# A change to a kernel

A Trainium2 kernel in raw Bass. Each change is traced through the code before it is run; then its result is given, and at the end why.

## The inputs

From the reference program:

~~~python
D_MODEL = 1024
BATCH = 1
SEQ = 512
DEPTH = 2
N_EVEN = (DEPTH + 1) // 2
N_ODD = DEPTH // 2
EPS = 1e-6
NEG_INF = -1e30
A_GROUPS = 4
A_GROUP_DIM = 128
A_CHUNK = 128
A_WIDTH = A_GROUPS * A_GROUP_DIM
B_HEADS = 8
B_KV_HEADS = 2
B_HEAD_DIM = 64
B_WIDTH = B_HEADS * B_HEAD_DIM
B_KV_WIDTH = B_KV_HEADS * B_HEAD_DIM
CMP_BLOCK = 32
CMP_STRIDE = 16
CMP_HIDDEN = 128
SLC_BLOCK = 64
SLC_TOPK = 16
WINDOW = 512
Q_BLOCK = 128
N_BRANCH = 3
MIX_WIDTH = A_WIDTH + B_WIDTH
EVEN_IN = 2 * A_WIDTH + B_WIDTH + 6 * B_KV_WIDTH + N_BRANCH * B_HEADS
EVEN_SPLITS = [int(c) for c in np.cumsum([A_WIDTH, A_WIDTH, B_WIDTH] + [B_KV_WIDTH] * 6)]
C_HEADS = 8
C_HEAD_DIM = 128
C_WIDTH = C_HEADS * C_HEAD_DIM
C_CHUNK = 64
ODD_IN = 4 * C_WIDTH
P_HEADS = 8
P_QDIM = 256
P_NKEYS = 128
P_TOPK = 16
P_EXPERTS = P_NKEYS * P_NKEYS
P_TOK_BLOCK = 128
kernel_name = "hybrid_gmlp_nsa_hgrn2_peer"
_drawn_inputs = setup_inputs
def setup_inputs(seed: int = 0) -> dict:
    key = jax.random.key(seed)
    ks = jax.random.split(key, 24)
    nrm = lambda k, shape, sc: jax.random.normal(k, shape, jnp.float32) * sc
    gain = lambda k, shape: 1.0 + 0.02 * jax.random.normal(k, shape, jnp.float32)
    return {
        "x": nrm(ks[0], (BATCH, SEQ, D_MODEL), 1.0),
        "norm_mix": gain(ks[1], (DEPTH, D_MODEL)),
        "norm_ffn": gain(ks[2], (DEPTH, D_MODEL)),
        "final_norm": gain(ks[3], (D_MODEL,)),
        "even_w_in": nrm(ks[4], (N_EVEN, D_MODEL, EVEN_IN), D_MODEL ** -0.5),
        "gmlp_ln_w": gain(ks[5], (N_EVEN, A_WIDTH)),
        "gmlp_w_s": nrm(ks[6], (N_EVEN, A_GROUPS, A_CHUNK, A_CHUNK), A_CHUNK ** -0.5),
        "gmlp_b_s": gain(ks[7], (N_EVEN, A_GROUPS, A_CHUNK)),
        "nsa_cmp_pos": nrm(ks[8], (N_EVEN, CMP_BLOCK, B_HEAD_DIM), 0.1),
        "nsa_ck_w1": nrm(ks[9], (N_EVEN, CMP_BLOCK * B_HEAD_DIM, CMP_HIDDEN), (CMP_BLOCK * B_HEAD_DIM) ** -0.5),
        "nsa_ck_w2": nrm(ks[10], (N_EVEN, CMP_HIDDEN, B_HEAD_DIM), CMP_HIDDEN ** -0.5),
        "nsa_cv_w1": nrm(ks[11], (N_EVEN, CMP_BLOCK * B_HEAD_DIM, CMP_HIDDEN), (CMP_BLOCK * B_HEAD_DIM) ** -0.5),
        "nsa_cv_w2": nrm(ks[12], (N_EVEN, CMP_HIDDEN, B_HEAD_DIM), CMP_HIDDEN ** -0.5),
        "even_w_out": nrm(ks[13], (N_EVEN, MIX_WIDTH, D_MODEL), MIX_WIDTH ** -0.5),
        "odd_w_in": nrm(ks[14], (N_ODD, D_MODEL, ODD_IN), D_MODEL ** -0.5),
        "hgrn_lower_bounds": nrm(ks[15], (DEPTH, C_WIDTH), 0.1),
        "hgrn_norm_w": gain(ks[16], (N_ODD, C_WIDTH)),
        "odd_w_out": nrm(ks[17], (N_ODD, C_WIDTH, D_MODEL), C_WIDTH ** -0.5),
        "peer_w_q": nrm(ks[18], (DEPTH, D_MODEL, P_HEADS * P_QDIM), D_MODEL ** -0.5),
        "peer_keys": nrm(ks[19], (DEPTH, P_HEADS, 2, P_NKEYS, P_QDIM // 2), (P_QDIM // 2) ** -0.5),
        "peer_u": nrm(ks[20], (DEPTH, P_EXPERTS, D_MODEL), D_MODEL ** -0.5),
        "peer_v": nrm(ks[21], (DEPTH, P_EXPERTS, D_MODEL), P_HEADS ** -0.5),
    }
def setup_inputs(seed=0):
    import zlib
    import numpy as np
    out = dict(_drawn_inputs(seed))
    spreads = {}
    factors = {'final_norm': 3.001, 'gmlp_ln_w': 2.728, 'hgrn_lower_bounds': 4.699, 'hgrn_norm_w': 3.397}
    for name, (base, spread) in spreads.items():
        noise = np.random.default_rng([zlib.crc32(name.encode()), seed]).standard_normal(out[name].shape)
        drawn = base * np.exp(spread * noise) if base else spread * noise
        out[name] = __import__('jax').numpy.asarray(drawn.astype(out[name].dtype))
    for name, factor in factors.items():
        out[name] = (out[name] * factor).astype(out[name].dtype)
    return out
~~~

## The kernel

This version passes the check below. Parts that the changes do not touch are left out, as marked.

~~~python
import concourse.bass as bass
from concourse import mybir
from contextlib import ExitStack
D_MODEL = 1024
SEQ = 512
DEPTH = 2
P = 128
TB = SEQ // P
KC = D_MODEL // P
EPS = 1e-6
NEG = -1e30
A_GROUPS = 4
# ... lines 13 to 21 left out
P_HEADS = 8
TOPK = 16
NKEYS = 128
ROW = 2 * D_MODEL
NBUF = 8
HALF = 2 * P
BLOCK = P_HEADS * TOPK
PHASE = 2 * BLOCK
SLOTS = DEPTH * TB * BLOCK
ALL_UNITS = SLOTS // TOPK
SLAB = (KC + 1) * HALF
WIDE = HALF + CMP_STRIDE
UNITS = 16
ATT = 102
HEADS_AT, HEAD_PACE = 20, 19
EVEN_AT = (-1000, 0)
# ... lines 38 to 44 left out
        self.sem = sem
    def at(self, n):
        return n + 1
class Chain:
    def __init__(self, eng, sem):
        self.eng, self.sem, self.n = eng, sem, 0
# ... lines 51 to 59 left out
    def reset(self):
        self.eng.sem_clear(self.sem)
        self.n = 0
def build(nc, x, wcol_mix, w_ffn, w_fin, w_even, ln_w, ws_t, b_s, pos, ck1, ck2, cv1, cv2, w_out_e,
# ... lines 64 to 70 left out
    with ExitStack() as ctx:
# ... lines 72 to 75 left out
        def event(name):
            return Event(sem(name))
# ... lines 78 to 98 left out
        RA = sb("region_a", [P, 18784])
        RG = sb("region_g", [P, NBUF * ROW])
        RH = sb("region_h", [P, 4 * D_MODEL])
        RC = sb("region_c", [P, 5632])
        X = sb("x_res", [P, TB + 1, D_MODEL])
        ident_t = sb("ident", [P, P])
        ident = ident_t[:]
# ... lines 106 to 113 left out
        PS = ctx.enter_context(nc.psum_tensor("ps", [P, 8, 512], fp32))
# ... lines 115 to 117 left out
        hTh = ta(KC, HALF)
        headT = ta(C_HEADS, HALF)
        qTs = ta(2, HALF)
        dots = ta(2 * TOPK)
        gact = ta(2 * TOPK)
        wts = ta(2 * TOPK)
# ... lines 124 to 157 left out
        to = taker(RA, over)
# ... lines 159 to 172 left out
        gath = carve(RG, 0, NBUF, ROW)
# ... lines 174 to 183 left out
        ring = tp(2 * P_HEADS, 2 * P)
# ... lines 185 to 208 left out
        lb_raw, lb_sig, masks_built = event("lb_raw"), event("lb_sig"), event("masks_built")
        n_ss, n_rs, n_xn, n_xT, n_hT = (event(n) for n in ("n_ss", "n_rs", "n_xn", "n_xT", "n_hT"))
        k_half, f_half, f_done, f_out, g_done, g_out = (event(n) for n in ("k_half", "f_half", "f_done", "f_out", "g_done", "g_out"))
        pos_set, hid_zero, c_half, hid_done, hid_out, cmp_done, cmp_out = (
            event(n) for n in ("pos_set", "hid_zero", "c_half", "hid_done", "hid_out", "cmp_done", "cmp_out"))
        cs_done, cz_ready, ce_ready, pc_ready = (event(n) for n in ("cs_done", "cz_ready", "ce_ready", "pc_ready"))
        v_half, v_done, v_out, u_half, u_done, u_out = (
            event(n) for n in ("v_half", "v_done", "v_out", "u_half", "u_done", "u_out"))
        ln_ss, ln_rs, ln_done, mix_done, a_ready, aT_done, aT_out = (
            event(n) for n in ("ln_ss", "ln_rs", "ln_done", "mix_done", "a_ready", "aT_done", "aT_out"))
        sc_done, z_ready, p_ready, coef_ready, ps_ready, pT_done, pT_out = (
            event(n) for n in ("sc_done", "z_ready", "p_ready", "coef_ready", "ps_ready", "pT_done", "pT_out"))
# ... lines 221 to 226 stand in the diff
            event(n) for n in ("qf_done", "ig_done", "sig_ready", "qg_free", "fg_ready", "lf_ready", "dd_ready",
                               "e_ready"))
        ke_ready, qe_ready, kd_ready, lv_done, lv_out, kdT_done, kdT_out, kv_done, s_ready = (
            event(n) for n in ("ke_ready", "qe_ready", "kd_ready", "lv_done", "lv_out", "kdT_done", "kdT_out",
                               "kv_done", "s_ready"))
        o_done, oss_ready, og_ready, ogT_done, ogT_out, pw_done, res_out = (
            event(n) for n in ("o_done", "oss_ready", "og_ready", "ogT_done", "ogT_out", "pw_done", "res_out"))
        pw_used = event("pw_used")
        routed, gexp_in, gexp_out = event("routed"), event("gexp_in"), event("gexp_out")
        dots_ready, w_ready, scaled_row = event("dots_ready"), event("w_ready"), event("scaled_row")
        slot_done, vd_done = event("slot_done"), event("vd_done")
        acc_out, f_ss, fin_done = event("acc_out"), event("f_ss"), event("fin_done")
        sumT_out, sum_back = event("sumT_out"), event("sum_back")
        gathered = [sem(f"gathered{i}") for i in range(NBUF)]
# ... lines 241 to 248 left out
            return ap.unsqueeze(len(shape)).broadcast_to(shape + [n])
        def bmid(ap, n):
            return ap.unsqueeze(1).broadcast_to([ap.shape[0], n, ap.shape[1]])
# ... lines 252 to 264 stand in the diff
                return 4 + bank if bank < 2 else bank
            return bank if o == 0 and bank < 2 else 2 + bank
        def rows_bank(job, t):
            return 6 if t or job > 1 else 4 * job
        def on_dve(s):
            return s % TOPK in (ATTENDED_ROWS if s in ATTENDED else DVE_ROWS[s // PHASE])
# ... lines 271 to 285 left out
        class Threads:
            def __init__(self, *gens):
                self.gens = [[next(g), g] for g in gens]
            def run(self, tick):
                while True:
                    due = [t for t in self.gens if t[0] is not None and t[0] <= tick]
                    if not due:
                        return
# ... lines 294 to 304 stand in the diff
        def even_slabs(q):
            out_ = [(("F", q, i), ((k_half, q), (f_done, 4 * q + 1), (f_half, q), (f_done, 4 * q + 3))[i])
                    for i in range(4)]
# ... lines 308 to 310 left out
            out_ += [(("U", q, i), ((u_half, q), (u_done, 2 * q + 1))[i]) for i in range(2)]
            return out_ + output_slabs(q)
        def output_slabs(o):
            return [(("O", o, j), (pw_used, 3 * o + j) if j < 3 else (pw_done, 4 * o + 3)) for j in range(4)]
        def routing_slabs(job, pair):
            n = P_HEADS * job + 2 * pair + 1
            return [(("R", job, pair, 0), (r_q, n)), (("R", job, pair, 1), (r_sc, n))]
        def odd_slabs(q):
            return [(("H", q, h, half_), (ig_done, C_HEADS * q + h)) for h in range(C_HEADS) for half_ in range(2)]
        first_order = even_slabs(0)
        F0, F1, F2, F3, G_, C0, C1, V0, V1, U0, U1, O0, O1, O2, O3 = even_slabs(1)
        R0 = [routing_slabs(0, pair) for pair in range(4)]
        order_ = [(*R0[0][0], 0), (*R0[0][1], 1), (*F0, 2), (*F1, 3), (*R0[1][0], 0), (*R0[1][1], 1), (*F2, 2),
# ... lines 324 to 326 left out
        for job in range(1, 4):
# ... lines 328 to 331 left out
            routes = [e for pair in range(4) for e in routing_slabs(job, pair)]
            order_ += [(*e, 4 if i % 4 == 2 else (place + i % 4 - i % 4 // 3) % 3) for i, e in enumerate(routes)]
        order_ = [(name, slot, user) for name, user, slot in order_]
        first_at = {name: i for i, (name, _) in enumerate(first_order)}
        slab_at = {name: i for i, (name, _, _) in enumerate(order_)}
# ... lines 337 to 345 left out
        def slab_of(*name):
            if name in first_at:
                return first_slabs[first_at[name] % 7]
            return slabs[order_[slab_at[name]][1]]
        def slab_there(eng, *name):
            if name in first_at:
                i = first_at[name]
                eng.wait_ge(first_in[i % 7], 16 * (i // 7 + 1))
            else:
                i = slab_at[name]
                eng.wait_ge(slab_in[order_[i][1]], slab_level[i])
        @block.sync
        def _(sp):
# ... lines 359 to 361 left out
            def dram_of(name):
# ... lines 363 to 379 left out
                _, job, pair, half_ = name
                return w_q[job // 2][:, 4 * half_:4 * half_ + 4, pair * 512:(pair + 1) * 512]
            def load(dst, name, there):
# ... lines 383 to 388 left out
                if name[0] == "R":
                    _, job, pair, half_ = name
# ... lines 391 to 443 left out
            sp.wait_ge(r_sc.sem, r_sc.at(4 * P_HEADS - 1))
# ... lines 445 to 450 left out
        def _(pool):
# ... lines 452 to 543 left out
            def mixers():
                yield from even_pieces(0)
                yield from even_pieces(1)
                yield from level_masks()
                for q in range(2):
                    yield from odd_pieces(q)
                yield from final_pieces()
            def routings():
# ... lines 552 to 571 stand in the diff
            a = nc.scalar
            link = Chain(act, act_chain)
            def even_pieces(q):
                t0 = EVEN_AT[q]
                if q == 0:
# ... lines 577 to 584 left out
                    for t in range(2):
                        yield t0 + 6 * t + 3
                        act.wait_ge(n_rs.sem, n_rs.at(t))
                        a.activation(XNr[2 - t], X[:, t, :], ACT.Copy, scale=est[:, t, 2:3]).then_inc(n_xn.sem, 1)
                spare = XNr[2]
                for t in range(2 * q):
# ... lines 591 to 597 left out
                    a.activation(spare, X[:, 2 * q + t, :], ACT.Copy, scale=est[:, t, 2:3]).then_inc(n_xn.sem, 1)
                for i in range(4):
# ... lines 600 to 608 left out
                    else:
                        bank = (6, 2)[i - 2]
# ... lines 611 to 634 left out
                a.activation(vcmp[:], PS[0:N_CMP, 7, 192:192 + 2 * HD], ACT.Copy).then_inc(cmp_out.sem, 1)
# ... lines 636 to 665 left out
            def gated_out(q, t):
                n = 2 * q + t
                act.wait_ge(aT_done.sem, aT_done.at(n))
                a.activation(headT[:, 0:4, t * P:(t + 1) * P], v3(PS[:, 7 - t, :], 4), ACT.Copy).then_inc(aT_out.sem, 1)
# ... lines 670 to 677 left out
            def scaled(q, u):
# ... lines 679 to 681 left out
                for br in range(2):
                    last = a.activation(zs[:, par, br, 0:nk], zs[:, par, br, 0:nk], ACT.Copy, scale=coef[:, par, br:br + 1])
                last.then_inc(ps_ready.sem, 1)
            def probabilities_out(q, u, br):
# ... lines 686 to 689 left out
                last = a.activation(pT[:, br, 0:nt, u % 2 * P:(u % 2 + 1) * P], v3(PS[:, 6, 0:nt * P], nt), ACT.Copy)
                last.then_inc(pT_out.sem, 1)
                if br == 1 and u % 2 == 1:
# ... lines 693 to 699 stand in the diff
            def transposed_rows(job, t):
                act.wait_ge(r_xT.sem, r_xT.at(2 * job + t))
                bank = rows_bank(job, t)
                a.activation(hTh[:, :, t * P:(t + 1) * P], PS[:, bank:bank + 2, :].rearrange("p a (b c) -> p (a b) c", b=4),
                             ACT.Copy).then_inc(r_hT.sem, 1)
            def routing_pieces(job):
                t0 = NORM_TICK[job]
                b0 = 2 * job
                for t in range(2):
                    yield t0 + NORM_GAP[job] * t
                    if job > 1 and t:
                        transposed_rows(job, 0)
# ... lines 712 to 734 stand in the diff
                a.activation(headT[:, h, :], PS[:, 7, HALF:2 * HALF], ACT.Copy, scale=hgcol[:, h:h + 1]
                             ).then_inc(ogT_out.sem, 1)
            def odd_pieces(q):
                s0 = PHASE * (q + 1)
                for t in range(2):
# ... lines 740 to 747 left out
                    a.activation(spare, X[:, 2 * q + t, :], ACT.Copy, scale=mst[:, t, 2:3]).then_inc(m_xn.sem, 1)
                for h in range(C_HEADS):
# ... lines 750 to 777 left out
                    a.activation(kdT, PS[:, 6, 0:HALF], ACT.Copy).then_inc(kdT_out.sem, 1)
# ... lines 779 to 791 left out
            def routings():
                for job in range(4):
                    yield from routing_pieces(job)
            def soft(n):
                act.wait_ge(gexp_in.sem, gexp_in.at(n))
                a.activation(gexp, best, ACT.Exp, bias=gstat[:, 0:1], accum_out=gstat[:, 1:2]).then_inc(gexp_out.sem, 1)
            def weigh(s):
                n, k = s // TOPK, s % TOPK
                c = (n % 2) * TOPK + k
# ... lines 801 to 804 left out
                i = a.activation(wts[:, c:c + 1], gact[:, c:c + 1], ACT.Copy, scale=gate[:, n % 2, k:k + 1])
                if on_dve(s):
                    i.then_inc(w_ready.sem, 1)
# ... lines 808 to 814 stand in the diff
                        if s == BLOCK * TURNED.stop:
                            act.wait_ge(sum_back.sem, sum_back.at(len(TURNED) - 1))
                        a.activation(diag[:, pe_n(s) % NBUF, :], ident, ACT.Copy, scale=wts[:, c:c + 1]
                                     ).then_inc(scaled_row.sem, 1)
            def final_squares(b):
                act.wait_ge(acc_out.sem, acc_out.at(TB + b))
                a.activation(headT.rearrange("p a b -> p (a b)")[:, 0:D_MODEL], X[:, b, :], ACT.Square, scale=1.0 / 32,
# ... lines 822 to 834 stand in the diff
                    final_squares(FINAL_SLOTS.index(s))
                if s % TOPK == TOPK - 1:
                    link.reset()
            threads.run(SLOTS)
            final_squares(TB - 1)
        @block.vector
        def _(dve):
            v = nc.vector
            link = Chain(dve, dve_chain)
            def even_pieces(q):
                t0 = EVEN_AT[q]
# ... lines 846 to 850 left out
                for t in range(2):
# ... lines 852 to 855 left out
                    v.tensor_tensor(hTe[:, :, t * P:(t + 1) * P], src.rearrange("p a (b c) -> p (a b) c", b=4),
                                    bc(wcol[:, 0, :], P), ALU.mult).then_inc(n_hT.sem, 1)
# ... lines 858 to 889 left out
                v.tensor_tensor(pc3, pc3, bc(csum[:], N_CMP), ALU.mult).then_inc(pc_ready.sem, 1)
                for t in range(2):
# ... lines 892 to 900 left out
                    v.tensor_reduce(mt, v3(gsq, 4), AXX, ALU.add).then_inc(ln_ss.sem, 1)
# ... lines 902 to 904 left out
                    v.tensor_tensor(v3(gvt, 4), v3(gvt, 4), bc(lnr[:, t, :], P), ALU.mult).then_inc(ln_done.sem, 1)
                for t in range(2):
# ... lines 907 to 910 left out
                    for gr in range(A_GROUPS):
                        cols = slice(gr * P, (gr + 1) * P)
                        last = v.scalar_tensor_tensor(gu[:, t, cols], PS[:, 7 - t, cols], bs_sb[:, gr:gr + 1], gu[:, t, cols],
                                                      ALU.add, ALU.mult)
                    last.then_inc(a_ready.sem, 1)
                for step in range(2, 4 * UNITS + 2, 2):
                    yield t0 + ATT + step
                    if step % 4 == 0:
# ... lines 919 to 924 stand in the diff
                nk = (2 * q + t + 1) * P
                dve.wait_ge(sc_done.sem, sc_done.at(n))
                after(dve, pT_done, 2 * (n - 2) + 1)
                z = zs[:, par, :, 0:nk]
                link(v.scalar_tensor_tensor(z, bmid(alibi[:, SEQ - nk:SEQ], 2), slope8(head_of(e, 2 * pair + c)),
                                            PS[:, 2:4, 0:nk], ALU.mult, ALU.add))
                link(v.tensor_reduce(nmax[:, par, :], z, AXX, ALU.max))
                v.tensor_scalar(nmax[:, par, :], nmax[:, par, :], -0.125, None, ALU.mult).then_inc(z_ready.sem, 1)
            def coefficients(q, u):
                n, par = UNITS * q + u, u % 2
                pair, t, e, c = unit(u)
                h = head_of(e, 2 * pair + c)
                dve.wait_ge(p_ready.sem, p_ready.at(n))
                link(v.reciprocal(coef[:, par, :], sums[:, par, :]))
                v.tensor_tensor(coef[:, par, :], coef[:, par, :], gates[:, 2 * q + t, 3 * h + 1:3 * h + 3], ALU.mult
                                ).then_inc(coef_ready.sem, 1)
            def added_out(o, bank):
                dve.wait_ge(pw_done.sem, pw_done.at(4 * o + bank))
                xs = X[:, 2 * (o % 2) + bank // 2, bank % 2 * 512:(bank % 2 + 1) * 512]
                v.tensor_tensor(xs, xs, PS[:, out_bank(o, bank), :], ALU.add).then_inc(res_out.sem, 1)
            def normed_rows(job, t):
# ... lines 946 to 948 left out
                v.scalar_tensor_tensor(XNr[b % 3], X[:, b % TB, :], rst[:, t, 1:2], wrow, ALU.mult, ALU.mult
                                       ).then_inc(r_xn.sem, 1)
            def routing_pieces(job):
# ... lines 952 to 957 stand in the diff
                b_ = bb.rearrange(halves, h=2, l=l)
                d_ = D[:, lev, :].rearrange(halves, h=2, l=l)
# ... lines 960 to 962 left out
            def queries_decayed(lev):
                l = 1 << lev
                d_ = D[:, lev, :].rearrange(halves, h=2, l=l)[:, :, 1, :]
                return v.tensor_tensor(d_, qs.rearrange(halves, h=2, l=l)[:, :, 1, :], d_, ALU.mult)
            def levels_out(n, pair):
                dve.wait_ge(lv_done.sem, lv_done.at(4 * n + pair))
                if pair:
                    after(dve, lv_out, 4 * n + pair - 1)
                if n == 0 and pair == 0:
                    dve.wait_ge(masks_built.sem, masks_built.at(0))
                for lev in (2 * pair, 2 * pair + 1):
# ... lines 974 to 976 left out
            def odd_pieces(q):
                s0 = PHASE * (q + 1)
                for t in range(2):
                    yield s0 + 6 * t + 5
                    dve.wait_ge(m_xT.sem, m_xT.at(2 * q + t))
                    v.tensor_tensor(hTh[:, :, t * P:(t + 1) * P], PS[:, 6:8, :].rearrange("p a (b c) -> p (a b) c", b=4),
                                    bc(wcol[:, 1, :], P), ALU.mult).then_inc(m_hT.sem, 1)
# ... lines 984 to 987 left out
                for h in range(C_HEADS):
# ... lines 989 to 995 left out
                    v.scalar_tensor_tensor(gs, gs, 1.0, gi[:, :, P:2 * P], ALU.add, ALU.mult).then_inc(qg_free.sem, 1)
# ... lines 997 to 1018 left out
                    v.tensor_tensor(qd, qs, eb, ALU.mult).then_inc(kd_ready.sem, 1)
# ... lines 1020 to 1029 left out
                    first, second = PS[:, 6, HALF:HALF + P], PS[:, 6, HALF + P:2 * HALF]
# ... lines 1031 to 1034 left out
                    else:
                        v.scalar_tensor_tensor(S0, carry[:, h, :], eb[:, P - 1:P], first, ALU.mult, ALU.add
# ... lines 1037 to 1040 left out
                    for t in range(2):
                        cols = slice(t * P, (t + 1) * P)
                        i = v.scalar_tensor_tensor(ob[:, cols], PS[:, 7, cols], ost[:, t:t + 1],
                                                   gsb[:, h % 2, cols],
                                                   ALU.mult, ALU.mult)
                    i.then_inc(og_ready.sem, 1)
                for bank in range(4):
                    yield head_tick(q, 7) + 26 + bank
                    added_out(2 + q, bank)
# ... lines 1050 to 1056 stand in the diff
                    yield from odd_pieces(q)
            def routings():
# ... lines 1059 to 1065 stand in the diff
                    link.need(m[p])
                    i = v.max_index(itop[:, p, 0:8], vtop[:, p, 0:8], s[:, p, :])
                link(i)
            def others(n):
                s = v3(ring[:, n % 16, :], 2)
# ... lines 1071 to 1087 left out
            def best_2():
                link(v.max(best[:, 8:16], cand2))
                link.mark(v.max_index(bpos[:, 8:16], best[:, 8:16], cand2))
                v.tensor_scalar(gstat[:, 0:1], best[:, 0:1], -1.0, None, ALU.mult).then_inc(gexp_in.sem, 1)
# ... lines 1092 to 1101 left out
            def gates_of(n):
# ... lines 1103 to 1110 left out
                v.tensor_scalar(gate[:, e, :], gexp, gstat[:, 2:3], None, ALU.mult).then_inc(routed.sem, 1)
            def early_ranking(n, step):
                if n >= ALL_UNITS:
                    return
                if step == 0:
                    first_best(n)
                if step == 1:
                    others(n)
                if step == 2:
                    second_best(n)
                if step == 3:
                    indices_as_floats()
            def late_ranking(n, step):
                if n >= ALL_UNITS:
                    return
                if step == 0:
                    sums_of_pairs()
                if step == 1:
                    best_1()
                if step == 2:
                    best_2()
                if step == 3:
                    places()
                if step in (4, 5):
# ... lines 1135 to 1145 stand in the diff
                n, k = s // TOPK, s % TOPK
# ... lines 1147 to 1153 stand in the diff
                v.tensor_copy(v3(sumT, 2), PS[:, 0:2, :]).then_inc(sumT_out.sem, 1)
            def block_out(b):
                if b in TURNED:
                    dve.wait_ge(sum_back.sem, sum_back.at(TURNED.index(b)))
# ... lines 1158 to 1160 left out
                xb = v3(X[:, b % TB, :], 2)
                v.tensor_tensor(xb, xb, PS[:, 0:2, :], ALU.add).then_inc(acc_out.sem, 1)
            def final_norm(b):
                dve.wait_ge(f_rs.sem, f_rs.at(b))
                dve.wait_ge(fin_in, 16)
                v.scalar_tensor_tensor(X[:, b, :], X[:, b, :], final_rstd[:, b:b + 1], wfin, ALU.mult, ALU.mult
# ... lines 1167 to 1179 stand in the diff
            for s in range(SLOTS):
                n, k = s // TOPK, s % TOPK
                dot_product(s)
                if s >= 2 and on_dve(s - 2):
                    row_added(s - 2)
                if s % BLOCK == 1 and s // BLOCK - 1 in TURNED:
# ... lines 1186 to 1192 stand in the diff
                threads.run(s)
                if s - 3 in FINAL_SLOTS:
                    final_norm(FINAL_SLOTS.index(s - 3))
                if k == TOPK - 1:
                    link.need(link.n)
                    link.reset()
            threads.run(SLOTS)
# ... lines 1200 to 1202 left out
        def _(pe):
            t = nc.tensor
            def even_pieces(q):
                t0 = EVEN_AT[q]
                for r in range(2):
                    yield t0 + 6 * r + 3
                    pe.wait_ge(n_xn.sem, n_xn.at(2 * q + r))
                    if q:
                        pe.wait_ge(r_hT.sem, r_hT.at(1))
# ... lines 1212 to 1214 left out
                for half_ in range(2):
                    W = slab_of("F", q, half_)[:, 0:KC * HALF].rearrange("p (c n) -> p c n", n=2 * HALF)
# ... lines 1217 to 1229 left out
                for half_ in range(2):
                    W = slab_of("F", q, 2 + half_)[:, 0:KC * HALF].rearrange("p (c n) -> p c n", n=2 * HALF)
# ... lines 1232 to 1243 left out
                W = slab_of("G", q)[:, 0:KC * 280].rearrange("p (c n) -> p c n", n=280)
# ... lines 1245 to 1254 left out
                for kv in range(2):
                    W = slab_of("C", q, kv)
# ... lines 1257 to 1335 left out
            def value_channels(q, i, part):
                slab_there(pe, "V", q, i)
                W = slab_of("V", q, i)[:, 0:KC * HALF].rearrange("p (c n) -> p c n", n=2 * HALF)
# ... lines 1339 to 1347 left out
            def gate_channels(q, i, part):
                slab_there(pe, "U", q, i)
                W = slab_of("U", q, i)[:, 0:KC * HALF].rearrange("p (c n) -> p c n", n=2 * HALF)
# ... lines 1351 to 1376 left out
            def scores(q, u):
                n = UNITS * q + u
                pair, r, e, c = unit(u)
# ... lines 1380 to 1399 left out
            def compressed_transposes(q, u):
                n = UNITS * q + u
                pair, r, e, _ = unit(u)
# ... lines 1403 to 1409 left out
            def values(q, u):
                n = UNITS * q + u
                pair, r, e, _ = unit(u)
# ... lines 1413 to 1415 left out
                if e == 0:
                    after(pe, pv_out, n // 4 - 1)
# ... lines 1418 to 1422 left out
            def row_transposes(src, done, bank=6):
                for c in range(KC):
                    i = t.transpose(PS[:, bank + c // 4, (c % 4) * P:(c % 4 + 1) * P], src[:, c * P:(c + 1) * P], ident)
# ... lines 1426 to 1432 stand in the diff
                    elif job > 1 and r:
                        pe.wait_ge(r_hT.sem, r_hT.at(2 * job))
                    elif job < 2:
                        pe.wait_ge(pv_out.sem, pv_out.at(4 * job + 3))
# ... lines 1437 to 1474 stand in the diff
                if part in (0, 2):
                    slab_there(pe, "H", q, h, part // 2)
# ... lines 1477 to 1481 left out
                for c in (2 * (part % 4), 2 * (part % 4) + 1):
                    if part < 8:
                        i = t.matmul(PS[:, 2, o * HALF:(o + 1) * HALF], W[:, c % 4, o * P:(o + 1) * P], hTh[:, c, :],
                                     start=c == 0, stop=c == KC - 1)
                    else:
                        i = t.matmul(PS[:, 3, o * HALF:(o + 1) * HALF], hTh[:, c, o * P:(o + 1) * P],
                                     W[:, c % 4, HALF:2 * HALF], start=c == 0, stop=c == KC - 1)
# ... lines 1489 to 1492 left out
            def output_piece(o, j, bank):
                slab_there(pe, "O", o, j)
                W = slab_of("O", o, j)[:, 0:2 * D_MODEL].rearrange("p (c n) -> p c n", n=D_MODEL)
                if o >= 2:
                    q = o - 2
                    pe.wait_ge(ogT_out.sem, ogT_out.at(C_HEADS * q + 2 * j + 1))
                    if bank < 2:
                        pe.wait_ge(qg_free.sem, qg_free.at(C_HEADS * q + 7))
                    else:
                        pe.wait_ge(lv_out.sem, lv_out.at(4 * (C_HEADS * q + 7) + bank))
                else:
# ... lines 1504 to 1510 stand in the diff
                        pe.wait_ge(scored.sem, scored.at(P_HEADS - 1))
                r, half_ = bank // 2, bank % 2
                for c in (2 * j, 2 * j + 1):
                    i = t.matmul(PS[:, out_bank(o, bank), :], headT[:, c, r * P:(r + 1) * P],
                                 W[:, c % 2, half_ * 512:(half_ + 1) * 512], start=c == 0, stop=c == C_HEADS - 1)
                if j == 3:
                    i.then_inc(pw_done.sem, 1)
                elif bank == 3:
                    i.then_inc(pw_used.sem, 1)
            def level_pair(q, n, pair):
                if n == C_HEADS * q and pair < 2:
                    pe.wait_ge(scored.sem, scored.at(P_HEADS * (q + 2) - 1))
                after(pe, lv_out, 4 * n + pair - 2)
                pe.wait_ge(ke_ready.sem, ke_ready.at(4 * n + pair))
                pe.wait_ge(qe_ready.sem, qe_ready.at(2 * n + pair // 2))
# ... lines 1526 to 1532 left out
            def odd_pieces(q):
                s0 = PHASE * (q + 1)
                for r in range(2):
                    yield s0 + 6 * r + 3
                    pe.wait_ge(m_xn.sem, m_xn.at(2 * q + r))
                    pe.wait_ge(r_hT.sem, r_hT.at(2 * (q + 1) + 1))
# ... lines 1539 to 1597 left out
            def mixers():
                for q in range(2):
                    yield from even_pieces(q)
                for q in range(2):
                    yield from odd_pieces(q)
            def routings():
                for job in range(4):
                    yield from routing_pieces(job)
            def row_product(s):
                b = s // BLOCK
                first = all(on_dve(r) for r in range(b * BLOCK, s))
                last = all(on_dve(r) for r in range(s + 1, (b + 1) * BLOCK))
                if first and b:
                    if b - 1 in TURNED:
                        sums_turned(b - 1)
                    after(pe, acc_out, b - 1)
                pe.wait_ge(scaled_row.sem, scaled_row.at(pe_n(s)))
# ... lines 1615 to 1627 stand in the diff
                pe.wait_ge(sumT_out.sem, sumT_out.at(TURNED.index(b)))
                for c in range(KC):
                    i = t.transpose(PS[:, c // 4, c % 4 * P:(c % 4 + 1) * P], sumT[:, c * P:(c + 1) * P], ident)
                i.then_inc(sum_back.sem, 1)
            pe.wait_ge(half_set, 1)
            threads = Threads(mixers(), routings())
            threads.run(-1)
            for s in range(SLOTS):
                threads.run(s)
                if not on_dve(s):
                    row_product(s)
            threads.run(SLOTS)
# ... lines 1640 to 1695 left out
~~~

## The check

Each version is built for the chip and then run in the instruction-level simulator with its race detector on. The run must end, and the outputs must be finite and agree with the reference within bounds. A version can fail by a data race, a semaphore race, a deadlock, NaN or inf, wrong values, a read of memory that it has not written, or a refusal by the build. The simulator fills memory that was never written with NaN and refuses most reads of bytes that still belong to an earlier tile. The race detector takes semaphore waits and drains, with what follows from them, as order. Queue order serves between TensorE's matmuls and transposes, except in the row-tile case below; on another engine it does not order a compute instruction's write after an earlier compute instruction's read, whatever the distance. It also counts as data races, when nothing orders them, two engines on one PSUM bank and 32-partition quadrant, reads included; two matmuls from different row tiles of one tiling mode into one bank and quadrant; and two Pool instructions in which different Q7 cores both read or both write the same 16 partitions, the cores being counted from each operand's start partition. A wait on an engine's compute instruction covers its earlier compute instructions. Most reads of SBUF or PSUM bytes last written under another tensor's name are refused, padding included.

## Change 1, to the kernel above

~~~diff
--- before.py
+++ after.py
@@ -221,6 +221,7 @@
         pcT_done, pcT_out, pv_done, pv_out = (event(n) for n in ("pcT_done", "pcT_out", "pv_done", "pv_out"))
         r_ss, r_xn, r_xT, r_hT, r_q, r_qo, r_sc, scored, ranked = (
             event(n) for n in ("r_ss", "r_xn", "r_xT", "r_hT", "r_q", "r_qo", "r_sc", "scored", "ranked"))
+        e_q, e_qo, e_sc, e_scored = (event(n) for n in ("e_q", "e_qo", "e_sc", "e_scored"))
         r_rs, o_rs, f_rs = event("r_rs"), event("o_rs"), event("f_rs")
         m_ss, m_rs, m_xn, m_xT, m_hT = (event(n) for n in ("m_ss", "m_rs", "m_xn", "m_xT", "m_hT"))
         qf_done, ig_done, sig_ready, qg_free, fg_ready, lf_ready, dd_ready, e_ready = (
@@ -252,13 +253,13 @@
         def v3(ap, a):
             return ap.rearrange("p (a b) -> p a b", a=a)
         def unit(u):
-            return u // 8, u // 4 % 2, u // 2 % 2, u % 2
+            return u // 4 % 2, u // 8, u // 2 % 2, u % 2
         def head_of(e, c):
             return 4 * e + c
         def slope8(h):
             return 8.0 * 2.0 ** -(h + 1)
         FIRST_OUT = {8: (0, 0), 10: (0, 1), 12: (0, 2), 14: (0, 3), 16: (1, 0), 18: (1, 1), 20: (1, 2), 24: (1, 3),
-                     28: (2, 0), 32: (2, 1), 44: (2, 2), 48: (2, 3), 58: (3, 0), 60: (3, 1)}
+                     28: (2, 0), 32: (2, 1), 40: (3, 0), 42: (3, 1), 58: (2, 2), 62: (2, 3)}
         SECOND_OUT = {14: (0, 0), 18: (0, 1), 22: (1, 0), 26: (1, 1), 34: (2, 0), 38: (2, 1), 58: (3, 0), 60: (3, 1)}
         def out_bank(o, bank):
             if o == 1:
@@ -294,11 +295,17 @@
                     first = min(due, key=lambda t: t[0])
                     first[0] = next(first[1], None)
         NORM_AT = HEADS_AT + 7 * HEAD_PACE + 30
-        NORM_TICK = (EVEN_AT[0] + ATT + 69, ATT + 70, PHASE + NORM_AT, 2 * PHASE + NORM_AT)
-        NORM_GAP = (6, 12, 4, 4)
+        EARLY = EVEN_AT[0] + ATT
+        NORM_TICK = (EARLY + 47, ATT + 70, PHASE + NORM_AT, 2 * PHASE + NORM_AT)
+        NORM_GAP = (28, 12, 4, 4)
+        FIRST_HEADS = (1, 0, 2, 3, 4, 5, 6, 7)
+        FREE_ROWS = 5
+        UNIT_1 = {2: (0,), 3: (1,), 4: (2, 3), 5: (4,), 6: (5,), 7: (6,), 8: (7,), 9: (8, 9), 10: (10,)}
+        def head_at(job, place_):
+            return place_ if job else FIRST_HEADS[place_]
         def route_tick(job, h):
             if job == 0:
-                return (-90, -60, 2, 14, 32, 44, 62, 74)[h]
+                return (-60, 0, 5, 14, 32, 44, 62, 74)[h]
             return NORM_TICK[job] + (22 if job == 1 else 9) + 7 * h - h % 2
         def head_tick(q, h):
             return PHASE * (q + 1) + HEADS_AT + HEAD_PACE * h
@@ -552,20 +559,24 @@
                 for job in range(4):
                     yield from routing_pieces(job)
             threads = Threads(mixers(), routings())
-            threads.run(-80)
-            pool.wait_ge(pw_done.sem, pw_done.at(3))
-            link.reset()
+            threads.run(EARLY + 60)
+            pool.wait_ge(pw_used.sem, pw_used.at(1))
             for s in range(SLOTS):
                 n, k = s // TOPK, s % TOPK
+                if s == FREE_ROWS:
+                    threads.run(-80)
+                    pool.wait_ge(pw_done.sem, pw_done.at(3))
+                    link.reset()
                 if k == 0:
                     pool.wait_ge(routed.sem, routed.at(n))
                 row_freed(pool, s - NBUF)
                 c = (n % 2) * TOPK + k
                 g.indirect_dma_start(
-                    out=gath[:, s % NBUF, :], out_offset=None, in_=uv[s // (2 * PHASE)],
+                    out=gath[:, (s + 1) % NBUF, :], out_offset=None, in_=uv[s // (2 * PHASE)],
                     in_offset=bass.IndirectOffsetOnAxis(ap=experts[:, c:c + 1], axis=0),
-                ).then_inc(gathered[s % NBUF], 16)
-                threads.run(s - NBUF)
+                ).then_inc(gathered[(s + 1) % NBUF], 16)
+                if s >= FREE_ROWS:
+                    threads.run(s - NBUF)
             threads.run(SLOTS)
         @block.scalar
         def _(act):
@@ -693,7 +704,7 @@
                     act.wait_ge(pcT_done.sem, pcT_done.at(n // 2))
                     a.activation(pcT, PS[0:N_CMP, 7, HALF:2 * HALF], ACT.Copy).then_inc(pcT_out.sem, 1)
             def heads_out(q, group):
-                pair, t = group // 2, group % 2
+                t, pair = group // 2, group % 2
                 act.wait_ge(pv_done.sem, pv_done.at(8 * q + 2 * group + 1))
                 a.activation(headT[:, 4 + 2 * pair:6 + 2 * pair, t * P:(t + 1) * P], v3(PS[:, 7, 0:HALF], 2), ACT.Copy
                              ).then_inc(pv_out.sem, 1)
@@ -712,23 +723,37 @@
                     act.wait_ge(res_out.sem, res_out.at(4 * job + (3 if job > 1 else 2 * t + 1)))
                     a.activation(XNr[(b0 + t) % 3], X[:, (b0 + t) % TB, :], ACT.Square, scale=1.0 / 32,
                                  accum_out=rst[:, t, 0:1]).then_inc(r_ss.sem, 1)
-                if job < 2:
-                    if job:
-                        act.wait_ge(pw_done.sem, pw_done.at(7))
+                    if job == 0 and t == 0:
+                        yield from first_head_out()
+                if job == 1:
+                    act.wait_ge(pw_done.sem, pw_done.at(7))
                     transposed_rows(job, 0)
-                yield t0 + NORM_GAP[job] + (2, 7, 4, 4)[job]
+                yield t0 + NORM_GAP[job] + (3, 7, 4, 4)[job]
                 transposed_rows(job, 1)
-                for h in range(P_HEADS):
-                    n = P_HEADS * job + h
-                    yield route_tick(job, h) + 5
+                for i in range(P_HEADS):
+                    n, h = P_HEADS * job + i, head_at(job, i)
+                    t1 = 1 if job == 0 and h == 0 else 0
+                    yield route_tick(job, i) + 5
                     act.wait_ge(r_q.sem, r_q.at(n))
                     after(act, r_sc, n - 1)
-                    a.activation(qTs, v3(PS[:, 4, :], 2), ACT.Copy).then_inc(r_qo.sem, 1)
-                    yield route_tick(job, h) + 7
+                    a.activation(qTs[:, :, t1 * P:HALF], v3(PS[:, 4, :], 2)[:, :, t1 * P:HALF], ACT.Copy
+                                 ).then_inc(r_qo.sem, 1)
+                    yield route_tick(job, i) + 7
                     act.wait_ge(r_sc.sem, r_sc.at(n))
                     after(act, ranked, 16 * (job - 1) + 8 + h)
-                    a.activation(ring.rearrange("p (t h) s -> p t h s", t=2)[:, :, h, :], v3(PS[:, 5, :], 2),
-                                 ACT.Copy).then_inc(scored.sem, 1)
+                    a.activation(ring.rearrange("p (t h) s -> p t h s", t=2)[:, t1:2, h, :],
+                                 v3(PS[:, 5, :], 2)[:, t1:2, :], ACT.Copy).then_inc(scored.sem, 1)
+            def first_head_out():
+                yield EARLY + 51.5
+                transposed_rows(0, 0)
+                yield EARLY + 56.5
+                act.wait_ge(e_q.sem, e_q.at(0))
+                a.activation(qTs[:, :, 0:P], v3(PS[:, 0, 0:HALF], 2), ACT.Copy).then_inc(e_qo.sem, 1)
+                yield EARLY + 59
+                act.wait_ge(e_sc.sem, e_sc.at(0))
+                a.activation(ring[:, 0, :], PS[:, 1, 0:HALF], ACT.Copy).then_inc(e_scored.sem, 1)
+                yield EARLY + 66
+                soft(0)
             def head_out(q, h):
                 n = C_HEADS * q + h
                 act.wait_ge(ogT_done.sem, ogT_done.at(n))
@@ -808,7 +833,7 @@
                 else:
                     link(i)
                     if s // BLOCK in TURNED:
-                        v_ = gath[:, s % NBUF, D_MODEL:ROW]
+                        v_ = gath[:, (s + 1) % NBUF, D_MODEL:ROW]
                         a.activation(v_, v_, ACT.Copy, scale=wts[:, c:c + 1]).then_inc(scaled_row.sem, 1)
                     else:
                         after(act, slot_done, pe_n(s) - NBUF)
@@ -822,13 +847,11 @@
                              accum_out=final_ss[:, b:b + 1]).then_inc(f_ss.sem, 1)
             act.wait_ge(half_set, 1)
             threads = Threads(mixers(), routings())
-            threads.run(-80)
-            soft(0)
             threads.run(-1)
             link.reset()
             for s in range(SLOTS):
                 weigh(s)
-                if s % TOPK == 3 and s // TOPK + 1 < ALL_UNITS:
+                if s == (s // TOPK) * TOPK + (3 if s > TOPK else 8) and s // TOPK + 1 < ALL_UNITS:
                     soft(s // TOPK + 1)
                 threads.run(s)
                 if s in FINAL_SLOTS:
@@ -919,6 +942,9 @@
                         coefficients(q, step // 4 - 1)
                     else:
                         biased(q, step // 4)
+                    if q == 0 and step == 46:
+                        added_out(0, 0)
+                        added_out(0, 1)
             def biased(q, u):
                 n, par = UNITS * q + u, u % 2
                 pair, t, e, c = unit(u)
@@ -952,6 +978,10 @@
                 for t in range(2):
                     yield NORM_TICK[job] + NORM_GAP[job] * t + 2 + 3 * (job == 1)
                     normed_rows(job, t)
+                    if job == 0 and t == 0:
+                        for step, d in enumerate((60.2, 60.4, 62.2, 62.4, 64.2, 64.4, 64.6, 66.2, 66.3, 66.4, 66.5)):
+                            yield EARLY + d
+                            ranking(0, step)
             halves = "p (b h l) -> p b h l"
             def distance(lev):
                 l = 1 << lev
@@ -1050,7 +1080,7 @@
             def mixers():
                 for q in range(2):
                     yield from even_pieces(q)
-                    for bank in range(4):
+                    for bank in range(0 if q else 2, 4):
                         yield EVEN_AT[q] + ATT + (65 if bank < 2 else 76 if q else 72) + bank
                         added_out(q, bank)
                 for q in range(2):
@@ -1059,7 +1089,11 @@
                 for job in range(4):
                     yield from routing_pieces(job)
             def first_best(n):
-                dve.wait_ge(scored.sem, scored.at(P_HEADS * (n // 16) + n % P_HEADS))
+                if n:
+                    at = n % P_HEADS if n > 15 else FIRST_HEADS.index(n % P_HEADS)
+                    dve.wait_ge(scored.sem, scored.at(P_HEADS * (n // 16) + at))
+                else:
+                    dve.wait_ge(e_scored.sem, e_scored.at(0))
                 s = v3(ring[:, n % 16, :], 2)
                 m = [link.mark(v.max(vtop[:, p, 0:8], s[:, p, :])) for p in range(2)]
                 for p in range(2):
@@ -1135,11 +1169,16 @@
                     looked_up(step - 4)
                 if step == 6:
                     gates_of(n)
+            def ranking(n, step):
+                if step < 4:
+                    early_ranking(n, step)
+                else:
+                    late_ranking(n, step - 4)
             def dot_product(s):
                 n, k = s // TOPK, s % TOPK
                 c = (n % 2) * TOPK + k
-                dve.wait_ge(gathered[s % NBUF], 16 * (s // NBUF + 1))
-                u_ = gath[:, s % NBUF, 0:D_MODEL]
+                dve.wait_ge(gathered[(s + 1) % NBUF], 16 * (s // NBUF + 1))
+                u_ = gath[:, (s + 1) % NBUF, 0:D_MODEL]
                 v.tensor_tensor_reduce(out=u_, in0=u_, in1=XNr[n // P_HEADS % 3], scale=1.0, scalar=0.0, op0=ALU.mult,
                                        op1=ALU.add, accum_out=dots[:, c:c + 1]).then_inc(dots_ready.sem, 1)
             def row_added(s):
@@ -1147,7 +1186,7 @@
                 c, xb = (n % 2) * TOPK + k, X[:, n // P_HEADS % TB, :]
                 dve.wait_ge(w_ready.sem, w_ready.at(dve_n(s)))
                 after(dve, vd_done, dve_n(s) - 1)
-                v.scalar_tensor_tensor(xb, gath[:, s % NBUF, D_MODEL:ROW], wts[:, c:c + 1], xb, ALU.mult, ALU.add
+                v.scalar_tensor_tensor(xb, gath[:, (s + 1) % NBUF, D_MODEL:ROW], wts[:, c:c + 1], xb, ALU.mult, ALU.add
                                        ).then_inc(vd_done.sem, 1)
             def sums_out(b):
                 after(dve, slot_done, pe_n(BLOCK * (b + 1) - 1))
@@ -1167,13 +1206,6 @@
                                        ).then_inc(fin_done.sem, 1)
             dve.wait_ge(half_set, 1)
             threads = Threads(mixers(), routings())
-            threads.run(-80)
-            for step in range(4):
-                early_ranking(0, step)
-            for step in range(7):
-                late_ranking(0, step)
-            for step in range(4):
-                early_ranking(1, step)
             threads.run(-1)
             link.need(link.n)
             link.reset()
@@ -1186,7 +1218,10 @@
                     sums_out(s // BLOCK - 1)
                 if s > BLOCK and s % BLOCK == (2 if s // BLOCK - 1 in TURNED else 1):
                     block_out(s // BLOCK - 1)
-                if k < 7:
+                if n == 0:
+                    for step in UNIT_1.get(k, ()):
+                        ranking(1, step)
+                elif k < 7:
                     late_ranking(n + 1, k)
                 if k >= 12:
                     early_ranking(n + 2, k - 12)
@@ -1426,7 +1461,7 @@
                 i.then_inc(done.sem, 1)
             def routing_pieces(job):
                 for r in range(2):
-                    yield NORM_TICK[job] + (NORM_GAP[job] * r + 2 + 4 * (job == 1) if job else 6 + 3 * r)
+                    yield NORM_TICK[job] + NORM_GAP[job] * r + (3.5, 6, 2, 2)[job]
                     pe.wait_ge(r_xn.sem, r_xn.at(2 * job + r))
                     if job < 2 and r == 0:
                         pe.wait_ge(res_out.sem, res_out.at(4 * job + 1))
@@ -1437,38 +1472,61 @@
                     else:
                         pe.wait_ge(ogT_out.sem, ogT_out.at(C_HEADS * (job - 2) + 7))
                     row_transposes(XNr[(2 * job + r) % 3], r_xT, rows_bank(job, r))
-                for h in range(P_HEADS):
-                    n = P_HEADS * job + h
+                    if job == 0 and r == 0:
+                        yield from first_head()
+                for at in range(P_HEADS):
+                    n, h = P_HEADS * job + at, head_at(job, at)
+                    t1 = 1 if job == 0 and h == 0 else 0
                     W = [slab_of("R", job, h // 2, half_)[:, 0:KC * HALF].rearrange("p (c n) -> p c n", n=2 * HALF)
                          for half_ in range(2)]
                     K = slab_of("R", job, h // 2, h % 2)[:, KC * HALF:SLAB]
                     for part in range(4):
-                        yield route_tick(job, h) + part
+                        yield route_tick(job, at) + part
                         if part < 2:
                             slab_there(pe, "R", job, h // 2, part)
                         if part == 0:
                             pe.wait_ge(r_hT.sem, r_hT.at(2 * job + 1))
-                            if h:
+                            if at:
                                 after(pe, r_qo, n - 1)
                             else:
                                 pe.wait_ge(res_out.sem, res_out.at(4 * job + 2))
                         p = part // 2
                         for c in range(4 * (part % 2), 4 * (part % 2) + 4):
-                            i = t.matmul(PS[:, 4, p * HALF:(p + 1) * HALF], W[c // 4][:, c % 4, h % 2 * HALF + p * P:h % 2 * HALF + (p + 1) * P],
-                                         hTh[:, c, :], start=c == 0, stop=c == KC - 1)
+                            i = t.matmul(PS[:, 4, p * HALF + t1 * P:(p + 1) * HALF],
+                                         W[c // 4][:, c % 4, h % 2 * HALF + p * P:h % 2 * HALF + (p + 1) * P],
+                                         hTh[:, c, t1 * P:HALF], start=c == 0, stop=c == KC - 1)
                     i.then_inc(r_q.sem, 1)
-                    yield route_tick(job, h) + 5
+                    yield route_tick(job, at) + 5
                     pe.wait_ge(r_qo.sem, r_qo.at(n))
-                    if h:
+                    if at:
                         after(pe, scored, n - 1)
                     else:
                         pe.wait_ge(res_out.sem, res_out.at(4 * job + 3))
-                    for r in range(2):
+                    for r in range(t1, 2):
                         for p in range(2):
                             i = t.matmul(PS[:, 5, r * HALF + p * P:r * HALF + (p + 1) * P],
                                          qTs[:, p, r * P:(r + 1) * P], K[:, p * P:(p + 1) * P],
                                          start=True, stop=True)
                     i.then_inc(r_sc.sem, 1)
+            def first_head():
+                W = [slab_of("R", 0, 0, half_)[:, 0:KC * HALF].rearrange("p (c n) -> p c n", n=2 * HALF)
+                     for half_ in range(2)]
+                K = slab_of("R", 0, 0, 0)[:, KC * HALF:SLAB]
+                for p in range(2):
+                    yield EARLY + (52.5, 55)[p]
+                    slab_there(pe, "R", 0, 0, 0)
+                    slab_there(pe, "R", 0, 0, 1)
+                    pe.wait_ge(r_hT.sem, r_hT.at(0))
+                    for c in range(KC):
+                        i = t.matmul(PS[:, 0, p * P:(p + 1) * P], W[c // 4][:, c % 4, p * P:(p + 1) * P],
+                                     hTh[:, c, 0:P], start=c == 0, stop=c == KC - 1)
+                i.then_inc(e_q.sem, 1)
+                yield EARLY + 57
+                pe.wait_ge(e_qo.sem, e_qo.at(0))
+                for p in range(2):
+                    i = t.matmul(PS[:, 1, p * P:(p + 1) * P], qTs[:, p, 0:P], K[:, p * P:(p + 1) * P],
+                                 start=True, stop=True)
+                i.then_inc(e_sc.sem, 1)
             def projections(q, h, part):
                 n = C_HEADS * q + h
                 W = slab_of("H", q, h, part % 4 // 2)[:, 0:KC * 256].rearrange("p (c n) -> p c n", n=512)
@@ -1504,7 +1562,7 @@
                     if j < 2:
                         pe.wait_ge(aT_out.sem, aT_out.at(2 * o + 1))
                     else:
-                        pe.wait_ge(pv_out.sem, pv_out.at(4 * o + 2 * (j - 2) + bank // 2))
+                        pe.wait_ge(pv_out.sem, pv_out.at(4 * o + 2 * (bank // 2) + j - 2))
                     if o and bank >= 2:
                         pe.wait_ge(z_ready.sem, z_ready.at(2 * UNITS - 1))
                     elif o:
@@ -1615,13 +1673,13 @@
                 if b not in TURNED:
                     for j in range(2):
                         i = t.matmul(PS[:, j, :], diag[:, pe_n(s) % NBUF, :],
-                                     gath[:, s % NBUF, D_MODEL + j * 512:D_MODEL + (j + 1) * 512], start=first,
+                                     gath[:, (s + 1) % NBUF, D_MODEL + j * 512:D_MODEL + (j + 1) * 512], start=first,
                                      stop=last)
                     i.then_inc(slot_done.sem, 1)
                     return
                 for c in range(KC):
                     i = t.matmul(PS[:, c // 4, c % 4 * P:(c % 4 + 1) * P],
-                                 gath[:, s % NBUF, D_MODEL + c * P:D_MODEL + (c + 1) * P], ident,
+                                 gath[:, (s + 1) % NBUF, D_MODEL + c * P:D_MODEL + (c + 1) * P], ident,
                                  start=first and c % 4 == 0, stop=last, is_transpose=True, skip_group_check=True)
                 i.then_inc(slot_done.sem, 1)
             def sums_turned(b):
~~~

### Trace

1. Hunks in order.
 - New events `e_q`, `e_qo`, `e_sc`, `e_scored`.
 - `unit` runs t outermost, and `FIRST_OUT` is re-timed.
 - `NORM_TICK[0]` becomes EARLY+47 with gap 28. `FIRST_HEADS = (1, 0, 2, ...)`, `FREE_ROWS`, `UNIT_1` and `head_at` are added. `route_tick` of job 0 changes.
 - Pool: five gathers go ahead after `pw_used.at(1)`; the row buffer is `(s + 1) % NBUF`.
 - ACT: `heads_out` group order, routing by place, `first_head_out` (PS 0 and 1, `qTs`, `ring[:, 0, :]`), the new `v_` slot, and `soft(0)` and `soft(1)` moved.
 - DVE: `added_out(0, 0)` and `(0, 1)` at step 46, ranking of unit 0 spread over ticks, `first_best` waits, `UNIT_1`, new row slots.
 - PE: transpose ticks, routing by place with `t1`, `first_head`, the `pv_out` index, new row slots.

2. Unit order. `unit` gives t = u // 8 and pair = u // 4 % 2, so group u // 4 equals 2t + pair. `heads_out` reads `t, pair = group // 2, group % 2`, which matches. Output piece j = 2 or 3 reads headT channels 4-5 or 6-7, that is pair j-2, for rows bank // 2. Its wait `4 * o + 2 * (bank // 2) + j - 2` names the same group. For (2,0) this is group 0; for (3,1) group 1; for (2,2) group 2. This closes.

3. Is `pw_done` still in bank order? `FIRST_OUT` now issues (3,0) at 40 and (3,1) at 42; banks 2 and 3 of j=3 are not in its table and come later in left-out lines, as before. `added_out(0, 0)` at step 46 waits `pw_done.at(0)`, which comes from tick 40, and that piece waits for group 1 (units 4-7). `res_out` still counts banks 0, 1, 2, 3, because the later loop starts at 2 for q=0.

4. Early gathers. RG holds 16384 columns, and seven slabs of 9*256 = 2304 fill 16128; this placement of `first_slabs` is an inference, as the carving line is left out. With the modulus of 7, O0 to O3 have indices 11 to 14 and slots 4, 5, 6, 0. Columns read are 9216-11264, 11520-13568, 13824-15872 and 0-2048. Rows s = 0..4 go to buffers 1..5, columns 2048-12288. These touch O0 and O1 only. `pw_used` is raised by bank 3 for j=0 and then j=1, so `at(1)` = 2 covers both and every earlier matmul. Buffers 6, 7 and 0 come from s = 5, 6, 7, after `pw_done.at(3)`. The shift by one fits these addresses.

5. Buffer semaphores: s and s+8 share a buffer and a semaphore, and dot, weigh, add and row product all use `(s + 1) % NBUF`. The level `16 * (s // NBUF + 1)` stays right: s = 7 uses buffer 0 at 16, s = 15 at 32.

6. PSUM for the early head. `rows_bank(0, 0)` is 0, so PE transposes into PS 0 and 1 after `res_out.at(1)`, which follows both `added_out` reads. ACT reads them and raises `r_hT`; `first_head` waits `r_hT.at(0)` before writing bank 0. Scores go to bank 1 after `e_qo`. Two `start` groups in bank 0 are complete one after the other, so the zero-region clear in the Trainium skill's PSUM page does no harm. Bank 0 and 1 copies wait on `e_q` and `e_sc`.

7. Ranking. Unit 0 waits `e_scored.at(0)`; unit n in 1..15 waits `scored` at `FIRST_HEADS.index(n % 8)`: unit 1 at place 0, unit 8 at place 1. Row tile 0 of head 0 comes from `first_head_out`, and `t1 = 1` leaves it alone later. Unit 1 reaches `best_2` (step 6) at k=6, and ACT runs `soft(1)` at s=8. At s=19 the formula gives 16+3. This closes.

8. Slab lifetime under the new head order. `routing_slabs(0, 0)` is unchanged: half 0 is released by `(r_q, 1)` and half 1 by `(r_sc, 1)`. W of a head reads both halves; K is `slab_of("R", job, h // 2, h % 2)[:, KC * HALF:SLAB]`, so head 0's keys lie in half 0 and head 1's in half 1. Is each released after its last read?
 In the old order head 0 is place 0: its score matmuls precede head 1's projections, which raise `r_q` number 1. That covers half 0's keys.
 In the new order place 0 is head 1 and place 1 is head 0. `i.then_inc(r_q.sem, 1)` at place 1 fires after head 0's projections. Only then does PE reach `route_tick + 5`, wait `r_qo.at(1)`, and read K of half 0 for r = 1 (`for r in range(t1, 2)`). The last read of half 0 is therefore after its release.

9. Is there a writer after that release? `order_` begins R0[0][0] in slot 0, R0[0][1] in 1, F0 in 2, F1 in 3, then R0[1][0] in slot 0. So ("R", 0, 1, 0) is the next load of the same slab, and its predecessor's user is `(r_q, 1)`, level 2. Head 2 and head 3 need that load, and it carries head 2's keys in `KC * HALF:SLAB`, the columns head 0 still reads. Nothing printed makes SP wait for `r_sc.at(1)` first; half 1's reload, R0[1][1], does wait on it, but it comes later in the order. The exact load loop is left out, but the user pair in `order_` is the release it is given.

10. Does another chain order them? PE's K read waits `r_qo.at(1)`, which ACT raises after `r_q.at(1)`. DMA write and K read both descend from `r_q` = 2 and neither waits on the other. The early `first_head` read of K does not remove the later one, since `t1 = 1` leaves row tile 1 to place 1. Half 1 is safe: head 1's scores precede `r_sc` number 1. Pairs 1 to 3 and jobs 1 to 3 keep natural order and are safe.

11. Waits at the new places: place 1 uses `after(pe, r_qo, 0)` and `after(pe, scored, 0)`; place 0 waits `res_out` 2 and 3 for banks 4 and 5. No cycle appears: head 2's half 0 needs `r_q` 2 and its half 1 needs `r_sc` 2, both of which PE raises before it waits for them.

12. Weighing. The printed places other than step 8 close or depend only on left-out placement. The reversed first pair moves the last key read behind the release that frees its slab, on every schedule. The forecast is a data race between the load of ("R", 0, 1, 0) and the score matmuls of head 0, row tile 1. The remaining doubt is the left-out SP load code, which could hold the key part back by another wait.

Verdict before the run: it fails with a data race (chance of passing: 10 in 100).

### Result

The version failed with a data race.

~~~text
RaceCondition: Single-core race (core 0)
READ(region_a) without proper synchronization with prior op WRITE(region_a) that updates slab_in0 to 64, but this READ only waited on slab_in0 >= 32. The prior op is SDMA packets on HWDGE queue of SP (qSPDynamicHW) engines 0,1,2,3,4,5,6,7,8,9,10,11,12,13,14,15 (#40 on engine 0).
Prior Instruction I-103 :  SP DMACopy out=[dt.float32@region_a_set+2048:[[18784, 128], [1, 256]]] in=[dt.float32@in_keys_dram_set+512:[[2048, 128], [1, 256]]] queue=qSPDynamicHW mode=Copy oob_is_err=True cce_op=AluOpType.bypass single_packet=False ant_dge_precooked=True  update:S[slab_in0]+=16
Current Instruction I-20852 :  PE Matmult wait:S[scored]>=1 out=[dt.float32@ps_set+2816:[[4096, 128], [1, 128]]] in=[dt.float32@region_a_set+2048:[[18784, 128], [1, 128]], dt.float32@region_a_set+11136:[[18784, 128], [1, 128]]] start_tensor_calc=True stop_tensor_calc=True tile_size=(128, 128) tile_position=(0, 0) 
~~~

## Trying a fix

Steps 8 to 10 found this fault: the write is the key load of ("R", 0, 1, 0), taking `slab_in0` to 64; the late read is head 0's row tile 1 score matmul at place 1, holding only level 32. The first pair's half 0 needs `r_sc.at(1)` as its release.

~~~diff
--- before.py
+++ after.py
@@ -322,5 +322,5 @@
         def routing_slabs(job, pair):
             n = P_HEADS * job + 2 * pair + 1
-            return [(("R", job, pair, 0), (r_q, n)), (("R", job, pair, 1), (r_sc, n))]
+            return [(("R", job, pair, 0), (r_sc if n == 1 else r_q, n)), (("R", job, pair, 1), (r_sc, n))]
         def odd_slabs(q):
             return [(("H", q, h, half_), (ig_done, C_HEADS * q + h)) for h in range(C_HEADS) for half_ in range(2)]
~~~

`n == 1` names only job 0, pair 0. `r_sc.at(1)` follows both last key reads and all projections of heads 1 and 0. PE raises it before it waits for head 2's slab, and the next load, R0[1][1], already needs that level, so no cycle appears. Slab counts stay the same. What remains is a second fault hidden by this one, in the early gathers, early ranking or left-out lines. Chance of passing: 77 in 100.

The patched version passed the check.

The run confirms the race is gone with the release at `r_sc.at(1)`, and no second fault showed; the patched version was not run on a chip. The patch cures the fault. It gives up reloading half 0 while place 1's scores are still pending. Half 1 keeps its `r_sc` release, although by the printed lines head 1's keys and both heads' projections are done with it at `r_q.at(1)`.

## Why change 1 failed

Each part of a slab may be overwritten only after its last read, keys included; the release in `routing_slabs` stands for all parts of its slab, so it must come after the last read of each. Before the change head 0 stood first, so its scores preceded head 1's projections and thus `r_q` number 2. A chip could be harmed: the Trainium skill says engines are unsynchronized except through semaphores, so head 2's keys could land before head 0's are read (not run).

The trace in hindsight. The forecast was right. Steps 8 to 10 decided it.

Step 7 is false in "Unit 1 reaches `best_2` (step 6) at k=6": `UNIT_1` has `6: (5,)` and `7: (6,)`, so `best_2` falls at k=7, still before `soft(1)` at s=8. Step 4's "These touch O0 and O1 only" holds among the output slabs. By the same placement, columns 2048-12288 also cover slots 1 to 3, last used by V1, U0 and U1, whose reads fall under the step's "every earlier matmul".

Step 4 rested on an inferred placement of `first_slabs`. The doubt of step 12 about the left-out load code is settled: no other wait holds the key part back. The patched version passed with the release of half 0 moved and nothing else, so the check found no other fault in the change.

To carry over. When a change reorders the consumers of a shared buffer, recheck each release event against the last read of every part of it in the new order: here the keys were read after the projection count that freed them.
